# A change to a kernel

A Trainium2 kernel in raw Bass. Each change is traced through the code before it is run; then its result is given, and at the end why.

## The inputs

From the reference program:

~~~python
D_MODEL = 1024
BATCH = 1
SEQ = 256
DEPTH = 2
N_A_LAYERS = DEPTH // 2
N_B_LAYERS = DEPTH - N_A_LAYERS
Q_BLOCK = 128
NEG_INF = -1e30
NORM_EPS = 1e-6
NSA_HEADS = 16
NSA_GROUPS = 4
NSA_HPG = NSA_HEADS // NSA_GROUPS
NSA_DH = 64
CMP_BLOCK = 32
CMP_STRIDE = 16
CMP_HIDDEN = 256
SLC_BLOCK = 64
SLC_TOP = 16
WINDOW = 512
FORCE_SCORE = 1e4
NSA_IN_WIDTH = NSA_HEADS * NSA_DH + 6 * NSA_GROUPS * NSA_DH + 3 * NSA_HEADS
MLA_HEADS = 8
QK_NOPE = 128
QK_ROPE = 64
MLA_V = 128
Q_LORA = 384
KV_LORA = 256
ROPE_THETA = 10000.0
FFN_HIDDEN = -(-8 * D_MODEL // (3 * 256)) * 256
_gather_bg = jax.vmap(jax.vmap(lambda src, idx: src[idx]))
N_MIXERS = 2
D_FF = 2816
CONV_WIDTH = 31
N_HEADS = 8
HEAD_DIM = 64
QK_WIDTH = N_HEADS * 2 * HEAD_DIM
V_WIDTH = N_HEADS * 2 * HEAD_DIM
RMS_EPS = 1e-6
SUBLN_EPS = 1e-5
LN_EPS = 1e-5
N_CONV_LAYERS = (DEPTH + 1) // 2
N_ATTN_LAYERS = DEPTH // 2
_drawn_inputs = setup_inputs
def setup_inputs(seed=0):
    out = dict(first_inputs(seed))
    for name, value in second_inputs(seed + 1).items():
        if name != "x":
            out[name + "_2"] = value
    return out
def setup_inputs(seed=0):
    import zlib
    import numpy as np
    out = dict(_drawn_inputs(seed))
    spreads = {}
    factors = {'a_attn_norm': 3.271,
     'a_q_norm': 7.081,
     'a_kcmp_norm': 8.0,
     'a_kslc_norm': 8.0,
     'a_kwin_norm': 8.0,
     'a_cmp_pos_k': 8.0,
     'a_cmp_pos_v': 4.598,
     'a_cmp_k_b1': 8.0,
     'a_cmp_v_b1': 8.0,
     'kv_norm': 7.716,
     'kv_c_norm': 7.987,
     'kv_k_norm': 8.0,
     'b_attn_norm': 8.0,
     'b_q_a_norm': 8.0,
     'b_q_norm': 8.0,
     'conv_b_pw1_2': 21.299,
     'conv_ln_b_2': 22.686,
     'attn_lambda_q1_2': 30.94,
     'attn_subln_g_2': 21.968,
     'ffn_norm_pre_2': 6.706,
     'ffn_norm_post_2': 8.0,
     'mix_norm_pre_2': 4.996,
     'mix_norm_post_2': 6.871,
     'conv_b_dw_2': 8.0,
     'conv_ln_g_2': 8.0,
     'conv_b_pw2_2': 8.0,
     'attn_lambda_q2_2': 8.0,
     'attn_lambda_k2_2': 8.0}
    for name, (base, spread) in spreads.items():
        noise = np.random.default_rng([zlib.crc32(name.encode()), seed]).standard_normal(out[name].shape)
        drawn = base * np.exp(spread * noise) if base else spread * noise
        out[name] = jnp.asarray(drawn.astype(out[name].dtype))
    for name, factor in factors.items():
        out[name] = (out[name] * factor).astype(out[name].dtype)
    return out
~~~

## The kernel

This version passes the check below. Parts that the changes do not touch are left out, as marked.

~~~python
from contextlib import ExitStack
import numpy as np
import concourse.bass as bass
from concourse import mybir
ALU = mybir.AluOpType
ACT = mybir.ActivationFunctionType
F32 = mybir.dt.float32
F32R = mybir.dt.float32r
AX = mybir.AxisListType.X
P = 128
T = 256
NT = T // P
D = 1024
DC = D // P
EPS = 1e-6
LN_EPS = 1e-5
# ... lines 17 to 37 left out
AHEAD = 5
BEHIND = 3
H3 = 8
# ... lines 41 to 46 stand in the diff
U_QKV, U_WO, U_F6, U_END = 141, 149, 152, 174
UNITS = U_END + 2
COLS = [("attn_norm", 8), ("kv_norm", 8), ("b_attn_norm", 8), ("ffn_norm", 16), ("ffn_pre", 32),
# ... lines 50 to 57 left out
NCOLS = _at
# ... lines 59 to 61 left out
for _n, _w in (("ident", 128), ("ones", 128), ("causal", 512), ("mask", 512), ("dist", 512),
# ... lines 63 to 94 left out
        before = max([last.get(b, -1) for row in banks for b in row])
# ... lines 96 to 141 left out
def build(nc, stream, cols_d, rows_d, wide_d, taps_d, x_d, const_d, out_d):
    ctx = ExitStack()
    with ctx:
        def sb(name, shape, dt=F32):
            return ctx.enter_context(nc.sbuf_tensor(name, shape, dt))
        def sem(name):
            return ctx.enter_context(nc.semaphore(name))
        raw = sb("raw", [P, 2, UNIT])
        whi = sb("whi", [P, 2, UNIT], F32R)
        wlo = sb("wlo", [P, 2, UNIT], F32R)
        x = sb("x", [P, NT, D])
        xn = sb("xn", [P, NT, D])
        hthi = sb("hthi", [P, DC, T], F32R)
        htlo = sb("htlo", [P, DC, T], F32R)
# ... lines 156 to 158 left out
        hidhi = sb("hidhi", [P, 2, T], F32R)
        hidlo = sb("hidlo", [P, 2, T], F32R)
        wide = sb("wide", [P, 2, D])
        cols = sb("cols", [P, NCOLS])
# ... lines 163 to 174 left out
        lam = sb("lam", [P, 8])
# ... lines 176 to 178 left out
        bank = [ctx.enter_context(nc.psum_tensor(f"bank{i}", [P, 512], F32)) for i in range(8)]
        acc, tp, gub = bank[0:4], bank[4:6], bank[6:8]
        ident = const[:, KO["ident"]:KO["ident"] + P]
        ones = const[:, KO["ones"]:KO["ones"] + P]
        def col(name, i=0):
            return cols[:, CO[name] + i:CO[name] + i + 1]
# ... lines 185 to 191 left out
        conv_c = proj[:, 2304:4352].rearrange("p (c n) -> p c n", c=8)
        conv_s = proj[:, 4352:6400].rearrange("p (c n) -> p c n", c=8)
        conv_r = proj[:, 6400:6912].rearrange("p (c n) -> p c n", c=2)
        tap_w = {c: (tr[:, 2048 + 1024 * (c - BY_DVE):3072 + 1024 * (c - BY_DVE)] if c < 7 else att[:, 0:1024])
                 .rearrange("p (g q n) -> p g q n", g=STACK, q=SHIFTS) for c in range(BY_DVE, 8)}
        stacked = [v.rearrange("p (g n) -> p g n", g=STACK) for v in (
# ... lines 198 to 204 stand in the diff
        sq1 = att[:, 0:NT * 24 * 64].rearrange("p (t n) -> p t n", t=NT)
        blk = tr[:, 6144:6144 + 1920]
        kd = tr[:, 6144:8192].rearrange("p (t g d n) -> p t g d n", t=NT, g=8, d=2)
# ... lines 208 to 216 left out
        blkhi = hthi[:, :, :].rearrange("p c n -> p (c n)")[:, 0:1920]
        blklo = htlo[:, :, :].rearrange("p c n -> p (c n)")[:, 0:1920]
# ... lines 219 to 229 left out
        junk = [proj[:, 2304 + i * PITCH:2304 + (i + 1) * PITCH] for i in range(6)]
# ... lines 231 to 234 left out
        s_sc = att[:, 0:1024].rearrange("p (i b n) -> p i b n", i=2, b=2)
        s_pr = att[:, 1024:2048].rearrange("p (i b n) -> p i b n", i=2, b=2)
# ... lines 237 to 242 stand in the diff
        s_hia, s_hib = sem("hi_a_done"), sem("hi_b_done")
        s_loa, s_lob = sem("lo_a_done"), sem("lo_b_done")
        s_usea, s_useb = sem("piece_a_used"), sem("piece_b_used")
        s_act, s_dve = sem("act_own"), sem("dve_own")
        s_x = sem("x_updated")
        s_std, s_rs = sem("std_done"), sem("rstd_done")
        s_gu, s_cgu = sem("gate_up_scaled"), sem("pw1_scaled")
        s_fin = sem("ffn_bank_finished")
        s_tr = sem("transposed")
        s_tf = [sem("transpose_bank_taken_0"), sem("transpose_bank_taken_1")]
        s_thi = sem("operand_hi_done")
        s_eva, s_evd = sem("step_taken_by_act"), sem("step_taken_by_dve")
        s_silu, s_hf, s_hh, s_hid = sem("silu_done"), sem("hidden_full"), sem("hidden_hi"), sem("hidden_done")
        s_fg = sem("gained_output_ready")
        s_half = sem("first_tile_done")
        s_sco, s_bia, s_exp, s_prob = sem("scores_done"), sem("scores_biased"), sem("exp_done"), sem("probs_done")
        s_pv = sem("values_summed")
        s_oh, s_ol, s_od = sem("output_hi_done"), sem("output_lo_done"), sem("output_taken")
        s_pss, s_phs = sem("post_square_summed"), sem("post_halves_added")
        s_pw, s_sig, s_glu = sem("pw1_gate_done"), sem("sigmoid_done"), sem("glu_done")
        s_out = sem("stored")
        s_tap, s_gtd = sem("tap_weights_loaded"), sem("gated_stored")
        s_stk = [sem(f"stacked_{i}") for i in range(SLOTS)]
        s_dw, s_cc = sem("chunk_convolved"), sem("chunk_biased")
        ev = {name: sem(name) for name in (
            "blk_ready", "sq1_ready", "ss1_ready", "qn_ready", "kd_ready",
            "hx_ready", "vz_ready", "gelu_in", "gelu_sig", "gelu_ready", "w2_done", "kcd_ready",
# ... lines 270 to 276 stand in the diff
        def pw1_ready(eng, u, m, c):
            if m == 0:
                eng.wait_ge(s_pw, sum(1 for w in PW1 for mm, q in enumerate(w) if mm == 0 and q % 2 and q <= 2 * c + 1))
            elif m == 1:
                eng.wait_ge(s_usea, u + 1)
            else:
                eng.wait_ge(s_useb, u + 1)
# ... lines 284 to 292 stand in the diff
            sp.dma_start(const[:, P:], const_d[:, P:NKEEP]).then_inc(s_ldk, 16)
            sp.dma_start(rows[:, :], rows_d[0].partition_broadcast(P)).then_inc(s_ldr, 16)
            sp.dma_start(biasc, const_d[:, NKEEP:NCONST]).then_inc(s_ldbc, 16)
            with sp.Fori(1, UNITS // 2) as i:
                for j in range(2):
                    sp.wait_ge(s_loa, i * 2 + (j - 1))
                    sp.dma_start(raw[:, j, 0:UA], stream[i * 2 + j, :, 0:UA]).then_inc(s_lda[j], 16)
                    sp.wait_ge(s_lob, i * 2 + (j - 1))
                    sp.dma_start(raw[:, j, UA:UNIT], stream[i * 2 + j, :, UA:UNIT]).then_inc(s_ldb[j], 16)
            for j in range(2):
                sp.wait_ge(s_lda[j], 16 * (UNITS // 2))
                sp.wait_ge(s_ldb[j], 16 * (UNITS // 2))
            for j in range(2):
                sp.wait_ge(s_x, 4 * UPDATES - 2 + 2 * j)
                sl = slice(j * 512, (j + 1) * 512)
                sp.dma_start(out_d.rearrange("(t p) n -> p t n", p=P)[:, :, sl], x[:, :, sl]).then_inc(s_out, 16)
            sp.wait_ge(s_out, 32)
        @block.gpsimd
        def _(pool):
# ... lines 312 to 317 left out
            for n in range(7):
                if n == 0:
                    pool.wait_ge(ev["cm1"], 1)
                if n == 2:
                    pool.wait_ge(s_ol, 16)
                    pool.wait_ge(s_x, 12)
# ... lines 324 to 349 left out
        def _(act):
            n = dict(own=0, thi=0)
            def own(ins):
                n["own"] += 1
                ins.then_inc(s_act, 1)
                act.wait_ge(s_act, n["own"])
            def hi_a(u, i=0):
                s = u % 2
                act.wait_ge(s_lda[s], i * 16 + 16 * (u // 2 + 1))
                if u >= 2:
                    act.wait_ge(s_usea, i * 2 + (u - 1))
                nc.scalar.activation(whi[:, s, 0:UA], raw[:, s, 0:UA], ACT.Copy).then_inc(s_hia, 1)
            def hi_b(u, i=0):
# ... lines 363 to 366 left out
                nc.scalar.activation(whi[:, s, UA:UNIT], raw[:, s, UA:UNIT], ACT.Copy).then_inc(s_hib, 1)
            def step(u, dst=None, m=None, first=False):
# ... lines 369 to 372 left out
                if dst is not None:
# ... lines 374 to 377 left out
                    for j, (c, w) in enumerate(STEPS[u][2]):
                        ins = nc.scalar.activation(dst(0, u, c, w), acc[banks[0][j]][:, 0:w], ACT.Copy,
                                                   scale=1.0 if m is None else rs[:, NORM:NORM + 1])
                    ins.then_inc(s_eva, 1)
            def evict(u, dst, m):
# ... lines 383 to 385 left out
                for j, (c, w) in enumerate(STEPS[u][2]):
                    ins = nc.scalar.activation(dst(0, u, c, w), acc[banks[0][j]][:, 0:w], ACT.Copy, scale=rs[:, NORM:NORM + 1])
                ins.then_inc(s_eva, 1)
            def sqrt_table():
                nc.scalar.activation(lam[:, 6:7], ident[:, 0:1], ACT.Sqrt)
            def sqrt(name, cnt, dim, eps, at=0):
                if RSTD[name] >= 1:
                    act.wait_ge(s_rs, RSTD[name])
                r = GJ if name == "kcmp" else P
                nc.scalar.activation(std[0:r, at:at + cnt], ss[0:r, at:at + cnt], ACT.Sqrt,
                                     scale=1.0 / dim, bias=eps).then_inc(s_std, 1)
# ... lines 397 to 415 stand in the diff
                                                   scale=1.0 if gain is None else gain)
                    ins.then_inc(s_thi, 1)
            def ffn(fi, m):
                f = FUNITS[fi]
                def chunk(j, i=0, first=False):
                    if first:
                        norm(m)
                    else:
                        hi_a(f + j + 1, i)
                    hi_b(f + j, i)
                    act.wait_ge(s_gu, i * 2 + (FC * fi + j + 1))
                    nc.scalar.activation(sg[:, j, :], gu[:, j, 0:T], ACT.Silu).then_inc(s_silu, 1)
# ... lines 428 to 461 left out
            def attention(kind, besides={}):
                base, cnt = ITEM0[kind], NITEM[kind]
                def post(i):
                    g = base + i
                    if kind == "nsa" and i % 4 == 3:
                        act.wait_ge(s_pv, g + 1)
                        nc.scalar.activation(hthi[:, i // 4, :], gub[(i // 4) % 2][:, 0:T], ACT.Copy).then_inc(s_oh, 1)
                    if kind == "mla":
                        act.wait_ge(s_pv, g + 1)
                        nc.scalar.activation(hthi[:, i, :], gub[i % 2][:, 0:T], ACT.Copy).then_inc(s_oh, 1)
# ... lines 472 to 482 left out
                for i in range(cnt + LAG):
# ... lines 484 to 486 left out
                    if i < cnt:
                        act.wait_ge(s_bia, g + 1)
                        act.wait_ge(s_tr, item_round(kind, i - 2) + 1 if i >= 2 else RD[kind])
                        for b in range(2):
                            nk = {"nsa": P * (i % 2 + 1), "mla": P * (b + 1), "diff": T}[kind]
                            ins = nc.scalar.activation(s_pr[:, g % 2, b, 0:nk], s_sc[:, g % 2, b, 0:nk], ACT.Exp,
                                                       scale=1.0 if kind == "nsa" else -1.0,
                                                       bias=nmax[:, g % 2, b:b + 1],
                                                       accum_out=lsum[:, g % 2, b:b + 1])
                        ins.then_inc(s_exp, 1)
                    if 1 <= i <= cnt:
# ... lines 498 to 500 left out
                        if g >= 2:
                            act.wait_ge(s_pv, g - 1)
# ... lines 503 to 512 stand in the diff
                    r = RD["kcvc"] + 1
                    act.wait_ge(s_tr, r + 1)
                    for b in range(2):
                        src = tp[r % 2][64 * b:64 * b + 64, :].rearrange("p (a n) -> p a n", a=2)
                        nc.scalar.activation(kc2[0:64, 1, :, b, :], src, ACT.Copy)
                        ins = nc.scalar.activation(kc2[64:128, 1, :, b, 0:T - 1], src[:, :, 1:T], ACT.Copy)
                    ins.then_inc(s_tf[r % 2], 1)
            hi_b(U_CMP)
            hi_a(U_CMP + 1)
            act.wait_ge(s_evd, plan[U_IN + 6][3])
            act.wait_ge(s_eva, plan[U_IN + 6][2])
# ... lines 524 to 530 left out
            hi_a(U_CMP + 2)
            hi_b(U_CMP + 2)
            for v in range(2):
                act.wait_ge(s_usea, U_CMP + 2 + v)
                act.wait_ge(ev["ss1_ready"], 1)
                ins = nc.scalar.activation(hx[:, v * T:(v + 1) * T], acc[2 + v][0:GJ, 0:CMP_HIDDEN], ACT.Copy)
# ... lines 537 to 540 left out
            for q in range(4):
                ins = nc.scalar.activation(att[:, q * GJ:(q + 1) * GJ], tp[r % 2][:, q * GJ:(q + 1) * GJ], ACT.Identity,
                                           bias=col("b1", q))
# ... lines 544 to 598 left out
            operand("op_bq", [(c, col("b_attn_norm", c)) for c in range(DC)], U_KVA + 1,
                    after_first=lambda: evict(U_KVA, lambda t, u, c, w: kva[:, t, c:c + w], 2))
# ... lines 601 to 657 left out
            for r in range(4):
                rr = RD["k2"] + r
                act.wait_ge(s_tr, rr + 1)
                nc.scalar.activation(kT2[:, 2 * r:2 * r + 2, :], tp[rr % 2][:, :].rearrange("p (a n) -> p a n", a=2),
                                     ACT.Copy, scale=col("knope")).then_inc(s_tf[rr % 2], 1)
            for r in range(2):
                rr = RD["kpe"] + r
                act.wait_ge(s_tr, rr + 1)
                nc.scalar.activation(kpT[:, 2 * r:2 * r + 2, :], tp[rr % 2][:, :].rearrange("p (a n) -> p a n", a=2),
                                     ACT.Copy).then_inc(s_tf[rr % 2], 1)
# ... lines 668 to 679 left out
            operand("op_conv", [(c, col("mix_pre", c)) for c in range(DC)], U_PW1)
            def biased(c):
                act.wait_ge(s_dw, c - BY_DVE + 1)
                nc.scalar.activation(conv_c[:, c, :], conv_bank[c], ACT.Identity, bias=col("b_dw", c)).then_inc(s_cc, 1)
            for w, chunks in enumerate(PW1):
                u = U_PW1 + w
                hi_b(u)
                hi_a(u + 1)
                if w == 0:
                    norm(5)
                for q in chunks:
                    if q % 2:
                        c = q // 2
                        act.wait_ge(s_cgu, c + 1)
                        nc.scalar.activation(sg[:, c % 2, :], gu[:, c % 2, T:2 * T], ACT.Sigmoid,
                                             bias=col("b_pw1", 8 + c)).then_inc(s_sig, 1)
# ... lines 696 to 698 left out
                biased(c)
            for q in range(4):
                act.wait_ge(ev["centred"], q + 1)
# ... lines 702 to 709 stand in the diff
                for c in (2 * q, 2 * q + 1):
                    ins = nc.scalar.activation(conv_s[:, c, :], conv_c[:, c, :], ACT.Silu, scale=col("ln_g", c),
                                               bias=col("ln_b", c))
                own(ins)
                h = slice(2 * q, 2 * q + 2)
                nc.scalar.activation(hthi[:, h, :], conv_s[:, h, :], ACT.Copy).then_inc(ev["conv_hi"], 1)
            mixer_out(U_PW2)
            post_mixer(1)
            operand("op_f4", [(c, col("ffn_pre", 8 + c)) for c in range(DC)], U_F4)
            ffn(3, 6)
            hi_a(U_F5 + 1)
            post_ffn(2, U_F4)
            operand("op_f5", [(c, col("ffn_pre", 16 + c)) for c in range(DC)], U_F5)
            ffn(4, 7)
            post_ffn(3, U_F5)
            operand("op_qkv", [(c, col("mix_pre", 8 + c)) for c in range(DC)], U_QKV)
# ... lines 726 to 735 left out
            for u in range(U_QKV, U_QKV + 8):
                step(u, lambda t, u, c, w: p3[:, t, (u - U_QKV) * PITCH + c:(u - U_QKV) * PITCH + c + w], 8, u == U_QKV)
                if u == U_QKV + 1:
                    act.wait_ge(ev["lam_sum"], 1)
                    nc.scalar.activation(lam[:, 2:4], lam[:, 0:2], ACT.Exp).then_inc(ev["lam_exp"], 1)
# ... lines 741 to 752 left out
        def _(pe):
# ... lines 754 to 760 left out
            def busy(cnt, of=hthi, out=gub[1]):
                for _ in range(cnt):
                    nc.tensor.matmul(out[:, 0:T], of[:, 0, 0:P], of[:, 1, :], start=True, stop=True)
            def rounds(name, cnt, per, blocks, first=0, spare=0):
                for q in range(cnt):
                    r = RD[name] + first + q
                    bank_free(r)
                    for j, (rows_out, width, src) in enumerate(blocks(q)):
                        ins = nc.tensor.transpose(tp[r % 2][0:rows_out, j * per:j * per + width], src,
                                                  const[0:width, KO["ident"]:KO["ident"] + width])
                    ins.then_inc(s_tr, 1)
                    busy(spare)
            def operand(name, src, nchunks):
                rounds(name, (nchunks + 1) // 2, P,
                       lambda q: [(P, P, src(t, 2 * q + j)) for j in range(min(2, nchunks - 2 * q)) for t in range(NT)])
            def operand_ahead(name, src, there, spare=(0, 0)):
# ... lines 777 to 785 left out
                busy(spare[0], hidhi)
                one(0)
                one(1)
                busy(spare[1], hidhi)
                return ready
            def x_operand(name, m):
                def there(q):
# ... lines 793 to 799 stand in the diff
                r = RD[name]
                pe.wait_ge(s_rs, RSTD[f"n{m}"] + 1)
                bank_free(r)
                for t in range(NT):
                    ins = nc.tensor.matmul(tp[r % 2][:, t * P:(t + 1) * P],
                                           rs[:, NORM + t:NORM + t + 1].to_broadcast([P, P]), ident, start=True, stop=True)
# ... lines 806 to 810 left out
            def step(u, k0=0, ready=None):
                kk, pitch, pieces = STEPS[u]
                s, end = u % 2, pieces[-1][0] + pieces[-1][1]
                banks, before, _, _ = plan[u]
# ... lines 815 to 823 stand in the diff
                        pe.wait_ge(s_lob, u + 1)
                        b_ready = True
                    for t in range(NT):
                        for j, (c, w) in enumerate(pieces):
                            sl = slice(k * pitch + c, k * pitch + c + w)
                            lhs = slice(t * P, (t + 1) * P)
                            ins = mm3(acc[banks[t][j]][:, 0:w], hthi[:, k0 + k, lhs], htlo[:, k0 + k, lhs],
                                      whi[:, s, sl], wlo[:, s, sl], k == 0, k == kk - 1)
                    if (k + 1) * pitch >= UA and not used_a:
# ... lines 833 to 835 left out
            def step_by_tile(u, hi, lo, k0):
# ... lines 837 to 839 left out
                pe.wait_ge(s_loa, u + 1)
# ... lines 841 to 856 left out
            def gate_up_first(f, ready):
                s = f % 2
                pe.wait_ge(s_loa, f + 1)
                for k in range(DC):
                    ready(k)
                    for half in range(2):
                        out, at = gub[0][:, half * T:(half + 1) * T], half * 1024 + k * P
                        nc.tensor.matmul(out, whi[:, s, at:at + P], hthi[:, k, :], start=k == half == 0, stop=False,
                                         skip_group_check=True)
                        nc.tensor.matmul(out, whi[:, s, at:at + P], htlo[:, k, :], start=False, stop=False,
                                         skip_group_check=True)
                        ins = nc.tensor.matmul(out, wlo[:, s, at:at + P], hthi[:, k, :], start=False, stop=k == DC - 1,
                                               skip_group_check=True)
                ins.then_inc(s_usea, 1)
            def gate_up(f, c, i=0, halfway=None):
                s, b = (f + c) % 2, c % 2
                pe.wait_ge(s_loa, i * 2 + (f + c + 1))
# ... lines 874 to 881 left out
            def down(f, fi, c, i=0, start=False, stop=False):
# ... lines 883 to 885 left out
                for j in range(2):
                    for t in range(NT):
                        lhs, sl = slice(t * P, (t + 1) * P), slice(UA + j * 512, UA + (j + 1) * 512)
                        nc.tensor.matmul(acc[2 * t + j][:, :], hidhi[:, b, lhs], whi[:, s, sl], start=start, stop=False,
                                         skip_group_check=True)
                        nc.tensor.matmul(acc[2 * t + j][:, :], hidhi[:, b, lhs], wlo[:, s, sl], start=False, stop=False,
                                         skip_group_check=True)
# ... lines 893 to 908 left out
            def down_prev(f, fi, i):
# ... lines 910 to 912 left out
                for t in range(NT):
                    for j in range(2):
                        lhs, sl = slice(t * P, (t + 1) * P), slice(UA + j * 512, UA + (j + 1) * 512)
                        for a, w in ((hidhi, whi), (hidhi, wlo), (hidlo, whi)):
                            ins = nc.tensor.matmul(acc[2 * t + j][:, :], a[:, 1, lhs], w[:, s, sl], start=False, stop=False,
                                                   skip_group_check=True)
# ... lines 919 to 999 left out
            pe.wait_ge(s_ldi, 16)
# ... lines 1001 to 1003 left out
            pe.wait_ge(s_eva, plan[U_IN + 3][2])
            pe.wait_ge(s_evd, plan[U_IN + 3][3])
# ... lines 1006 to 1011 left out
            for w in range(3):
                u = U_CMP + w
                s = u % 2
                for m in range(12 if w < 2 else 8):
                    e = 12 * w + m
                    v = e // 16
                    if m == 0:
                        pe.wait_ge(s_loa, u + 1)
# ... lines 1020 to 1135 left out
            for w, chunks in enumerate(PW1):
                u = U_PW1 + w
                s = u % 2
                pe.wait_ge(s_loa, u + 1)
                for m, q in enumerate(chunks):
# ... lines 1141 to 1144 left out
                    for k in range(DC):
# ... lines 1146 to 1148 left out
                        ins = mm3(gub[(q // 2) % 2][:, (q % 2) * T:(q % 2 + 1) * T], whi[:, s, at:at + P],
                                  wlo[:, s, at:at + P], hthi[:, k, :], htlo[:, k, :], k == 0, k == DC - 1)
                        if len(chunks) == 2 and m == 1 and k == 0:
# ... lines 1152 to 1169 left out
            mean_of(range(4, 6))
            convolve(7)
            mean_of(range(6, 8)).then_inc(ev["mean_done"], 1)
# ... lines 1173 to 1181 stand in the diff
            ffn(3, 6)
            ffn(4, 7)
            step(U_QKV, ready=x_operand("op_qkv", 8))
# ... lines 1185 to 1196 left out
            busy(24, hidhi, acc[3])
# ... lines 1198 to 1203 left out
        def _(dve):
            n = dict(own=0)
            V = nc.vector
            def own(ins):
                n["own"] += 1
                ins.then_inc(s_dve, 1)
                dve.wait_ge(s_dve, n["own"])
            def lo_a(u, i=0):
                s = u % 2
                dve.wait_ge(s_hia, i * 2 + (u + 1))
                V.tensor_tensor(wlo[:, s, 0:UA], raw[:, s, 0:UA], whi[:, s, 0:UA].bitcast(F32), ALU.subtract)\
                    .then_inc(s_loa, 1)
# ... lines 1216 to 1241 left out
            def add_steps(first):
                for u in range(first, first + 3):
                    step(u)
                    a, w = (u - first) * PITCH, STEPS[u][2][0][1]
                    for t in range(NT):
                        ins = V.tensor_tensor(x[:, t, a:a + w], x[:, t, a:a + w], acc[plan[u][0][t][0]][:, 0:w], ALU.add)
                        if u == first + 2:
                            ins.then_inc(s_x, 2)
                    if u < first + 2:
                        ins.then_inc(s_evd, 1)
            def rstd(name, cnt, r=P, at=0):
                dve.wait_ge(s_std, RSTD[name] + 1)
                V.reciprocal(rs[0:r, at:at + cnt], std[0:r, at:at + cnt]).then_inc(s_rs, 1)
# ... lines 1255 to 1258 left out
            def copied_rows(name):
                r = RD[name]
# ... lines 1261 to 1271 stand in the diff
                                                     scalar=gain, in1=hi[:, dst, :].bitcast(F32),
                                                     op0=ALU.mult, op1=ALU.subtract)
                    ins.then_inc(s_tf[r % 2], 1)
            both = rb[:, :].unsqueeze(1).to_broadcast([P, 2, T])
            def ffn(fi, m):
                f = FUNITS[fi]
                def chunk(j, i=0, first=False):
                    lo_a(f + j + 1, i)
# ... lines 1280 to 1291 left out
                    V.tensor_copy(hidhi[:, j, :], hidf[:, j, :]).then_inc(s_hh, 1)
                    dve.wait_ge(s_hh, i * 2 + (FC * fi + j + 1))
                    V.tensor_tensor(hidlo[:, j, :], hidf[:, j, :], hidhi[:, j, :].bitcast(F32), ALU.subtract)\
# ... lines 1295 to 1300 left out
            def add_ffn(f):
                for j in range(2):
                    for t in range(NT):
# ... lines 1304 to 1308 left out
                        V.tensor_tensor(x[:, t, sl], x[:, t, sl], acc[2 * t + j][:, :], ALU.add).then_inc(s_x, 1)
            def post_ffn(k, row):
# ... lines 1311 to 1329 left out
                for j in range(2):
                    for t in range(NT):
                        add_scaled(t, slice(j * 512, (j + 1) * 512)).then_inc(s_x, 1)
# ... lines 1333 to 1335 left out
            def add_first_half(k):
                for q in range(2):
# ... lines 1338 to 1340 left out
                    ins.then_inc(s_x, 1)
            def add_second_half(k):
                dve.wait_ge(s_fg, POST_BASE[k] + POST_PIECES[k])
                for t in range(NT):
                    add_scaled(t, slice(512, 1024)).then_inc(s_x, 1)
# ... lines 1346 to 1373 left out
            def attention(kind, besides={}):
                base, cnt = ITEM0[kind], NITEM[kind]
                def bias(i):
# ... lines 1377 to 1403 left out
                def probs(i):
# ... lines 1405 to 1419 left out
                    else:
                        own(V.scalar_tensor_tensor(out=pw[:, s, at + 2:at + 3], in0=pw[:, s, at + 1:at + 2], scalar=lam[:, 4:5],
# ... lines 1422 to 1425 left out
                def post(i):
                    if kind == "nsa" and i % 4 == 3:
                        c = i // 4
                        dve.wait_ge(s_oh, c + 1)
                        V.tensor_tensor(htlo[:, c, :], gub[c % 2][:, 0:T], hthi[:, c, :].bitcast(F32), ALU.subtract)\
                            .then_inc(s_ol, 1)
                    if kind == "mla":
                        dve.wait_ge(s_oh, 8 + i + 1)
                        V.tensor_tensor(htlo[:, i, :], gub[i % 2][:, 0:T], hthi[:, i, :].bitcast(F32), ALU.subtract)\
                            .then_inc(s_ol, 1)
                for i in range(cnt + LAG):
                    if i < cnt:
                        bias(i)
                    if 1 <= i <= cnt:
                        probs(i - 1)
                    if i in besides:
# ... lines 1442 to 1450 stand in the diff
                    for half in range(2):
                        src = kc2[:, v, :, :, :].rearrange("p a b n -> p (a b) n").rearrange("p g (j c r) -> p g j c r", c=8, r=2)
                        src = src[:, :, half:half + NCMP, :, 0].rearrange("p g j c -> p c g j")
                        at = (v * 16 + half * 8) * GJ
                        pos = cols[:, CO["pos"] + v * 16 + half * 8:CO["pos"] + v * 16 + half * 8 + 8]
                        ins = V.tensor_tensor(blk[:, at:at + 8 * GJ].rearrange("p (c g j) -> p c g j", c=8, g=G1), src,
                                              pos.unsqueeze(2).unsqueeze(3).to_broadcast([P, 8, G1, NCMP]), ALU.add)
                own(ins)
            for u in range(U_IN, U_IN + 7):
                step(u, lambda t, u, c, w: p1[:, t, (u - U_IN) * PITCH + c:(u - U_IN) * PITCH + c + w], 0, u == U_IN,
                     blocks if u == U_IN + 5 else None)
                if u == U_IN + 4:
                    r = RD["kcvc"]
                    dve.wait_ge(s_tr, r + 1)
                    for b in range(2):
                        src = tp[r % 2][64 * b:64 * b + 64, :].rearrange("p (a n) -> p a n", a=2)
# ... lines 1467 to 1470 left out
            for v in range(2):
                h = slice(v * 16 * GJ, (v + 1) * 16 * GJ)
                own(V.tensor_copy(blkhi[:, h], blk[:, h]))
                V.tensor_tensor(blklo[:, h], blk[:, h], blkhi[:, h].bitcast(F32), ALU.subtract).then_inc(ev["blk_ready"], 1)
# ... lines 1475 to 1502 left out
            for r in range(4):
                rr = RD["q1"] + r
                dve.wait_ge(s_tr, rr + 1)
                V.tensor_scalar(qT[:, 2 * r:2 * r + 2, :], tp[rr % 2][:, :].rearrange("p (a n) -> p a n", a=2),
                                col("q_norm"), DH ** -0.5, ALU.mult, ALU.mult).then_inc(s_tf[rr % 2], 1)
# ... lines 1508 to 1630 left out
            for r in range(4):
                rr = RD["q2"] + r
                dve.wait_ge(s_tr, rr + 1)
                V.tensor_scalar(qT[:, 2 * r:2 * r + 2, :], tp[rr % 2][:, :].rearrange("p (a n) -> p a n", a=2),
                                col("qnope"), None, ALU.mult).then_inc(s_tf[rr % 2], 1)
# ... lines 1636 to 1666 left out
            for w, chunks in enumerate(PW1):
                u = U_PW1 + w
                lo_b(u)
                lo_a(u + 1)
                if w == 0:
                    norm_rows("r_conv", 5)
                for m, q in enumerate(chunks):
                    if q % 2:
# ... lines 1675 to 1679 left out
                        V.scalar_tensor_tensor(out=conv_u[:, c, PAD:PAD + T], in0=gu[:, c % 2, 0:T], scalar=col("b_pw1", c),
# ... lines 1681 to 1686 left out
            dve.wait_ge(ev["mean_done"], 1)
            mean = mean_bank.unsqueeze(1).to_broadcast([P, 2, T])
            for q in range(4):
# ... lines 1690 to 1701 stand in the diff
                    dve.wait_ge(ev["conv_hi"], q)
                    V.tensor_tensor(htlo[:, h, :], conv_s[:, h, :], hthi[:, h, :].bitcast(F32), ALU.subtract)\
                        .then_inc(ev["conv_lo"], 1)
            dve.wait_ge(s_ldw[1], 16)
            mixer_out(U_PW2, 1, 2, lambda sl: wide[:, 1, sl])
            operand("op_f4", [(c, col("ffn_pre", 8 + c)) for c in range(DC)], lambda: add_second_half(1))
            ffn(3, 6)
            post_ffn(2, 3)
            operand("op_f5", [(c, col("ffn_pre", 16 + c)) for c in range(DC)], lambda: add_second_half(2))
            ffn(4, 7)
            post_ffn(3, 4)
            operand("op_qkv", [(c, col("mix_pre", 8 + c)) for c in range(DC)], lambda: add_second_half(3))
            lv = rows[:, RO["lambda"]:RO["lambda"] + 256].rearrange("p (a b n) -> p a b n", a=2, b=2)
            own(V.tensor_tensor(lamt[:, :].rearrange("p (a n) -> p a n", a=2), lv[:, :, 0, :], lv[:, :, 1, :], ALU.mult))
            V.tensor_reduce(lam[:, 0:2], lamt[:, :].rearrange("p (a n) -> p a n", a=2), AX, ALU.add).then_inc(ev["lam_sum"], 1)
            def q3_copies(first):
                for r in (first, first + 1):
                    rr = RD["q3"] + r
                    dve.wait_ge(s_tr, rr + 1)
                    for j in range(2):
                        ins = V.tensor_scalar(qT[:, 2 * r + j, :], tp[rr % 2][:, j * T:(j + 1) * T],
# ... lines 1723 to 1746 left out
def chunks(w, pitch=None):
# ... lines 1748 to 1864 left out
~~~

## The check

Each version is built for the chip and then run in the instruction-level simulator with its race detector on. The run must end, and the outputs must be finite and agree with the reference within bounds. A version can fail by a data race, a semaphore race, a deadlock, NaN or inf, wrong values, a read of memory that it has not written, or a refusal by the build. The simulator fills memory that was never written with NaN and refuses most reads of bytes that still belong to an earlier tile. The race detector takes semaphore waits and drains, with what follows from them, as order. Queue order serves between TensorE's matmuls and transposes, except in the row-tile case below; on another engine it does not order a compute instruction's write after an earlier compute instruction's read, whatever the distance. It also counts as data races, when nothing orders them, two engines on one PSUM bank and 32-partition quadrant, reads included; two matmuls from different row tiles of one tiling mode into one bank and quadrant; and two Pool instructions in which different Q7 cores both read or both write the same 16 partitions, the cores being counted from each operand's start partition. A wait on an engine's compute instruction covers its earlier compute instructions. Most reads of SBUF or PSUM bytes last written under another tensor's name are refused, padding included.

## Change 1, to the kernel above

~~~diff
--- before.py
+++ after.py
@@ -41,6 +41,7 @@
 LAMBDA_INIT = 0.8 - 0.6 * float(np.exp(-0.3))
 UNIT, UA = 3072, 2048
 PITCH = UNIT // DC
+U0 = 2 * PITCH
 U_IN, U_CMP, U_OUT, U_F1 = 0, 7, 10, 13
 U_KVA, U_QA, U_KVB, U_QB, U_MO, U_F2 = 35, 36, 37, 39, 41, 44
 U_F3, U_PW1, U_PW2, U_F4, U_F5 = 66, 88, 94, 97, 119
@@ -198,7 +199,7 @@
             xn[:, :, :].rearrange("p t n -> p (t n)")[:, 0:STACK * UPITCH], proj[:, 4352:4352 + STACK * UPITCH], att[:, 1024:1024 + STACK * UPITCH])]
         gated = nc.dram_tensor("gated", (8, P, UPITCH), F32, kind="Internal").ap()
         conv_bank = {c: acc[(c - BY_DVE) % 4][:, (c - BY_DVE) // 4 * T:((c - BY_DVE) // 4 + 1) * T] for c in range(BY_DVE, 8)}
-        mean_bank, var_bank = tp[0][:, 0:T], tp[1][:, 0:T]
+        mean_bank, var_cols, root_bank = tp[0][:, 0:T], tp[1][:, 0:NT], tp[0][:, T:2 * T]
         diff_o = proj[:, 0:NT * D].rearrange("p (t n) -> p t n", t=NT)
         qT = tr[:, 0:2048].rearrange("p (c n) -> p c n", c=8)
         kz = tr[:, 2048:6144].rearrange("p (m g n) -> p m g n", m=2, g=8)
@@ -237,6 +238,8 @@
         s_pt = att[:, 2048:3072].rearrange("p (i n) -> p i n", i=2)
         s_ldx, s_ldc, s_ldk, s_ldr = sem("x_loaded"), sem("cols_loaded"), sem("const_loaded"), sem("rows_loaded")
         s_ldi, s_ldbc = sem("identity_loaded"), sem("compressed_bias_loaded")
+        s_ldn, s_ld0 = sem("first_gain_loaded"), sem("first_rows_loaded")
+        s_hi0, s_lo0 = sem("first_rows_hi"), sem("first_rows_lo")
         s_lda = [sem("piece_a_loaded_0"), sem("piece_a_loaded_1")]
         s_ldb = [sem("piece_b_loaded_0"), sem("piece_b_loaded_1")]
         s_ldw = [sem("wide_loaded_0"), sem("wide_loaded_1")]
@@ -270,7 +273,7 @@
             "gates_ready", "cs0", "cs1", "cm0", "cm1", "ce0", "ce1", "cp0", "cp1", "kz_zeroed",
             "ckv_ready", "qa_ready", "k2_sq", "k2_ss", "q2_sq", "q2_ss", "k2n_ready", "q2n_ready", "kpe_ready",
             "qpe_ready", "conv_early", "mean_done", "centred", "sq_ready", "var_done",
-            "conv_std", "lny_ready", "conv_hi", "conv_lo",
+            "conv_std", "conv_rstd", "conv_rows", "lny_ready", "conv_hi", "conv_lo",
             "lam_sum", "lam_exp", "sub_ready")}
         plan = projection_plan()
         block = ctx.enter_context(nc.Block())
@@ -284,9 +287,12 @@
         @block.sync
         def _(sp):
             sp.dma_start(const[:, 0:P], const_d[:, 0:P]).then_inc(s_ldi, 16)
-            sp.dma_start(x[:, :, :], x_d.rearrange("(t p) n -> p t n", p=P)).then_inc(s_ldx, 16)
-            sp.dma_start(raw[:, 0, 0:UA], stream[0, :, 0:UA]).then_inc(s_lda[0], 16)
-            sp.dma_start(cols[:, :], cols_d).then_inc(s_ldc, 16)
+            sp.dma_start(cols[:, 0:DC], cols_d[:, 0:DC]).then_inc(s_ldn, 16)
+            sp.dma_start(x[:, :, 0:512], x_d.rearrange("(t p) n -> p t n", p=P)[:, :, 0:512]).then_inc(s_ldx, 16)
+            sp.dma_start(raw[:, 0, 0:U0], stream[0, :, 0:U0]).then_inc(s_ld0, 16)
+            sp.dma_start(x[:, :, 512:], x_d.rearrange("(t p) n -> p t n", p=P)[:, :, 512:]).then_inc(s_ldx, 16)
+            sp.dma_start(raw[:, 0, U0:UA], stream[0, :, U0:UA]).then_inc(s_lda[0], 16)
+            sp.dma_start(cols[:, DC:], cols_d[:, DC:]).then_inc(s_ldc, 16)
             sp.dma_start(raw[:, 0, UA:UNIT], stream[0, :, UA:UNIT]).then_inc(s_ldb[0], 16)
             sp.dma_start(raw[:, 1, 0:UA], stream[1, :, 0:UA]).then_inc(s_lda[1], 16)
             sp.dma_start(raw[:, 1, UA:UNIT], stream[1, :, UA:UNIT]).then_inc(s_ldb[1], 16)
@@ -397,19 +403,21 @@
             def norm(m):
                 for t in range(NT):
                     if m == 0:
-                        act.wait_ge(s_ldx, 16)
+                        act.wait_ge(s_ldx, 32)
                     else:
                         act.wait_ge(s_x, 4 * m + t - 1)
                     ins = nc.scalar.activation(xn[:, t, :], x[:, t, :], ACT.Square, accum_out=ss[:, NORM + t:NORM + t + 1])
                 own(ins)
                 sqrt(f"n{m}", 2, D, EPS, NORM)
-            def operand(name, chunks, free, after_first=None, out=hthi):
+            def operand(name, chunks, free, after_first=None, out=hthi, between={}):
                 if free:
                     act.wait_ge(s_useb, free)
                 for a in range(0, len(chunks), 2):
                     r = RD[name] + a // 2
                     if a == 2 and after_first is not None:
                         after_first()
+                    if a in between:
+                        between[a]()
                     act.wait_ge(s_tr, r + 1)
                     for j, (dst, gain) in enumerate(chunks[a:a + 2]):
                         ins = nc.scalar.activation(out[:, dst, :], tp[r % 2][:, j * T:(j + 1) * T], ACT.Copy,
@@ -503,10 +511,16 @@
                         nc.scalar.activation(s_pt[:, g % 2, 0:w], tp[r % 2][:, 0:w], ACT.Copy).then_inc(s_tf[r % 2], 1)
                     if i in besides:
                         besides[i]()
-            hi_a(0)
+            def first_rows():
+                act.wait_ge(s_ld0, 16)
+                nc.scalar.activation(whi[:, 0, 0:U0], raw[:, 0, 0:U0], ACT.Copy).then_inc(s_hi0, 1)
+                act.wait_ge(s_ldn, 16)
+                act.wait_ge(s_ldi, 16)
+            def further_rows():
+                act.wait_ge(s_lda[0], 16)
+                nc.scalar.activation(whi[:, 0, U0:UA], raw[:, 0, U0:UA], ACT.Copy).then_inc(s_hia, 1)
+            operand("op_attn", [(c, col("attn_norm", c)) for c in range(DC)], 0, between={0: first_rows, 4: further_rows})
             act.wait_ge(s_ldc, 16)
-            act.wait_ge(s_ldi, 16)
-            operand("op_attn", [(c, col("attn_norm", c)) for c in range(DC)], 0)
             for u in range(U_IN, U_IN + 7):
                 step(u, lambda t, u, c, w: p1[:, t, (u - U_IN) * PITCH + c:(u - U_IN) * PITCH + c + w], 0, u == U_IN)
                 if u == U_IN + 4:
@@ -702,8 +716,8 @@
                 h = slice(2 * q, 2 * q + 2)
                 nc.scalar.activation(conv_s[:, h, :], conv_c[:, h, :], ACT.Square).then_inc(ev["sq_ready"], 1)
             act.wait_ge(ev["var_done"], 1)
-            nc.scalar.activation(conv_r[:, 0, :], var_bank, ACT.Sqrt, bias=LN_EPS)\
-                .then_inc(ev["conv_std"], 1)
+            nc.scalar.activation(conv_r[:, 0, 0:NT], var_cols, ACT.Sqrt, bias=LN_EPS).then_inc(ev["conv_std"], 1)
+            nc.scalar.activation(lam[:, 6:7], ident[:, 0:1], ACT.Silu)
             act.wait_ge(s_useb, U_PW2)
             for q in range(4):
                 act.wait_ge(ev["lny_ready"], q + 1)
@@ -793,7 +807,7 @@
                     if m in AFTER_POST:
                         pe.wait_ge(s_x, 4 * m - 3 + (0, 1, 3, 3)[q])
                     elif q % 2 == 0:
-                        pe.wait_ge(s_x, 4 * m - 2 + q) if m else pe.wait_ge(s_ldx, 16)
+                        pe.wait_ge(s_x, 4 * m - 2 + q) if m else pe.wait_ge(s_ldx, 16 + 8 * q)
                 return operand_ahead(name, lambda t, c: x[:, t, c * P:(c + 1) * P], there,
                                      (18, 10) if m in AFTER_POST else (0, 0))
             def norm_rows(name, m):
@@ -815,9 +829,14 @@
                 if before >= 0:
                     pe.wait_ge(s_eva, plan[before][2])
                     pe.wait_ge(s_evd, plan[before][3])
-                pe.wait_ge(s_loa, u + 1)
+                if u == U_IN:
+                    pe.wait_ge(s_lo0, 1)
+                else:
+                    pe.wait_ge(s_loa, u + 1)
                 used_a = b_ready = False
                 for k in range(kk):
+                    if u == U_IN and k == 2:
+                        pe.wait_ge(s_loa, 1)
                     if ready is not None:
                         ready(k)
                     if k * pitch + end > UA and not b_ready:
@@ -1173,9 +1192,17 @@
             for c in range(8):
                 if c % 2 == 0:
                     pe.wait_ge(ev["sq_ready"], c // 2 + 1)
-                ins = nc.tensor.matmul(var_bank, ones, conv_s[:, c, :], start=c == 0, stop=c == 7)
+                for t in range(NT):
+                    ins = nc.tensor.matmul(var_cols[:, t:t + 1], conv_s[:, c, t * P:(t + 1) * P], ones[:, 0:1],
+                                           start=c == t == 0, stop=c == 7, skip_group_check=True)
             ins.then_inc(ev["var_done"], 1)
-            busy(40, hidhi)
+            busy(4, hidhi)
+            pe.wait_ge(ev["conv_rstd"], 1)
+            for t in range(NT):
+                ins = nc.tensor.matmul(root_bank[:, t * P:(t + 1) * P], conv_r[:, 1, t:t + 1].to_broadcast([P, P]), ident,
+                                       start=True, stop=True)
+            ins.then_inc(ev["conv_rows"], 1)
+            busy(20, hidhi)
             step(U_PW2, ready=lambda k: pe.wait_ge(ev["conv_lo"], k // 2 + 1) if k % 2 == 0 else None)
             for u in range(U_PW2 + 1, U_PW2 + 3):
                 step(u)
@@ -1261,11 +1288,13 @@
                 dve.wait_ge(s_tr, r + 1)
                 V.tensor_copy(rb[:, :], tp[r % 2][:, 0:T]).then_inc(s_tf[r % 2], 1)
                 dve.wait_ge(s_tf[r % 2], r // 2 + 1)
-            def operand(name, chunks, after_first=None, hi=hthi, lo=htlo):
+            def operand(name, chunks, after_first=None, hi=hthi, lo=htlo, between={}):
                 for a in range(0, len(chunks), 2):
                     r = RD[name] + a // 2
                     if a == 2 and after_first is not None:
                         after_first()
+                    if a in between:
+                        between[a]()
                     dve.wait_ge(s_thi, OPN[name] + a // 2 + 1)
                     for j, (dst, gain) in enumerate(chunks[a:a + 2]):
                         ins = V.scalar_tensor_tensor(out=lo[:, dst, :], in0=tp[r % 2][:, j * T:(j + 1) * T],
@@ -1442,9 +1471,15 @@
                         besides[i]()
                     if i >= LAG:
                         post(i - LAG)
-            lo_a(0)
+            def first_rows():
+                dve.wait_ge(s_hi0, 1)
+                V.tensor_tensor(wlo[:, 0, 0:U0], raw[:, 0, 0:U0], whi[:, 0, 0:U0].bitcast(F32), ALU.subtract).then_inc(s_lo0, 1)
+                dve.wait_ge(s_ldn, 16)
+            def further_rows():
+                dve.wait_ge(s_hia, 1)
+                V.tensor_tensor(wlo[:, 0, U0:UA], raw[:, 0, U0:UA], whi[:, 0, U0:UA].bitcast(F32), ALU.subtract).then_inc(s_loa, 1)
+            operand("op_attn", [(c, col("attn_norm", c)) for c in range(DC)], between={0: first_rows, 4: further_rows})
             dve.wait_ge(s_ldc, 16)
-            operand("op_attn", [(c, col("attn_norm", c)) for c in range(DC)])
             def blocks():
                 dve.wait_ge(s_tf[(RD["kcvc"] + 1) % 2], (RD["kcvc"] + 1) // 2 + 1)
                 for v in range(2):
@@ -1690,12 +1725,13 @@
                 h = slice(2 * q, 2 * q + 2)
                 V.tensor_tensor(conv_c[:, h, :], conv_c[:, h, :], mean, ALU.subtract).then_inc(ev["centred"], 1)
             dve.wait_ge(ev["conv_std"], 1)
-            own(V.reciprocal(conv_r[:, 1, :], conv_r[:, 0, :]))
+            V.reciprocal(conv_r[:, 1, 0:NT], conv_r[:, 0, 0:NT]).then_inc(ev["conv_rstd"], 1)
             dve.wait_ge(ev["centred"], 4)
+            dve.wait_ge(ev["conv_rows"], 1)
             for q in range(5):
                 if q < 4:
                     h = slice(2 * q, 2 * q + 2)
-                    V.tensor_tensor(conv_c[:, h, :], conv_c[:, h, :], conv_r[:, 1, :].unsqueeze(1).to_broadcast([P, 2, T]),
+                    V.tensor_tensor(conv_c[:, h, :], conv_c[:, h, :], root_bank.unsqueeze(1).to_broadcast([P, 2, T]),
                                     ALU.mult).then_inc(ev["lny_ready"], 1)
                 if q >= 1:
                     h = slice(2 * q - 2, 2 * q)
~~~

### Trace

1. The hunks in the diff's order.
- `U0 = 2 * PITCH` = 768: the first two k rows of unit 0.
- `var_cols` = `tp[1][:, 0:2]`; `root_bank` = `tp[0][:, 256:512]`.
- New semaphores `s_ldn`, `s_ld0`, `s_hi0`, `s_lo0`.
- New events `conv_rstd`, `conv_rows`.
- SP: `cols` split at column 8, `x` split at column 512 with both halves on `s_ldx`, `raw[:, 0, 0:UA]` split at 768 over `s_ld0` and `s_lda[0]`.
- ACT: `norm(0)` waits for 32; `operand` takes `between`; `first_rows` and `further_rows` replace `hi_a(0)`.
- ACT: square root over 2 columns, then a Silu into `lam[:, 6:7]`.
- PE: the x wait becomes `16 + 8 * q`; `step(U_IN)` waits on `s_lo0`, and on `s_loa` at k = 2; variance goes to columns, then two broadcast matmuls into `root_bank`.
- DVE: the matching `between`, a 2-column reciprocal, and a multiply that reads `root_bank`.

2. Weight split. SP writes `raw[:, 0, 0:768]` with `s_ld0` and `raw[:, 0, 768:2048]` with `s_lda[0]`. ACT waits `s_ld0` 16, writes `whi[:, 0, 0:768]` and raises `s_hi0`. DVE waits `s_hi0` 1, writes `wlo` and raises `s_lo0`. At a = 4 ACT waits `s_lda[0]` 16 and raises `s_hia` to 1; DVE then raises `s_loa` to 1. With `PITCH` = 384, k = 0 covers columns 0:384, k = 1 covers 384:768, and k = 2 starts at 768, if the pitch in `STEPS[0]` is 384 (that table is left out). The PE wait at k = 2 stands before those matmuls. The totals of `s_hia` and `s_loa` stay as they were.

3. Does the refill of slot 0 race? The loop with i = 1, j = 0 waits `s_loa` >= 1 before it writes `raw[:, 0, 0:UA]`. That increment follows DVE's read of 768:2048 and covers DVE's earlier instruction on 0:768. ACT's reads are ordered before it by `s_hi0` and `s_hia`. The next increment of `s_lda[0]` is therefore also after the wait for 16. Closed.

4. Can `between` deadlock? ACT at a = 4 runs `further_rows` before `act.wait_ge(s_tr, r + 1)` for round 2, so it needs only the load and rounds 0 and 1. DVE at a = 4 needs `s_hia` before its wait on `s_thi`. PE at k = 2 waits `s_loa` 1 ahead of `ready(2)`, and the chain to it does not use round 2. Rounds 0 and 1 are issued by `one(0)` and `one(1)` in advance. No cycle appears.

5. Column constants. `COLS` begins with `("attn_norm", 8)`, so the gains are columns 0:8, exactly the `s_ldn` piece, provided the offsets start at 0 (the initialising line is left out). ACT and DVE both wait `s_ldn` before the first gain. Both wait `s_ldc` after the operand, before their other columns. ACT still waits `s_ldi`, needed by `sqrt_table`.

6. Split of x. SP issues, with no wait anywhere between them:
`sp.dma_start(x[:, :, 0:512], ...).then_inc(s_ldx, 16)`, then the `s_ld0` load, then `sp.dma_start(x[:, :, 512:], ...).then_inc(s_ldx, 16)`.
PE waits `pe.wait_ge(s_ldx, 16 + 8 * q)` for even q: 16 at q = 0, 32 at q = 2. Round 0 reads chunks 0 and 1 and round 1 reads chunks 2 and 3, all in columns 0:512. Round 2 starts at column 512. As byte ranges the plan is right.

7. Is `s_ldx` >= 16 evidence that the first half has landed? Two DMAs in flight share the semaphore. The DMA page of the Trainium skill says completion is not FIFO per issuing engine. It also says that, with two DMAs in flight on one semaphore, a wait for the first's count can pass on increments of the second, and advises one semaphore per in-flight slot. Here 10 increments of the first and 6 of the second, or all 16 of the second, satisfy the wait at 16. The intervening `s_ld0` load has no wait and orders nothing. PE's identity wait `s_ldi` 16 concerns another DMA. The wait is thus one that different increments can meet, and `x[:, :, 0:512]` could be transposed before it is written.

8. Do neighbouring waits repair this? `norm(0)` waits for 32, which only both full counts reach, but ACT gets there in the first step, after PE's transposes. `s_out` also has two DMAs, waited at 32 only, so it lacks this fault. `s_lda[0]` has its second DMA gated by `s_loa`. The `s_ldx` wait for 16 has no such gate.

9. Variance. `start=c == t == 0` is true only at c = 0, t = 0. That start clears the bits of `tp[1]`; t = 1 at c = 0 finds its column clear and overwrites, and later chunks add. Each output is 128 tokens by 1 column, the ones column contracted over channels. All later matmuls have start false, so no partial sum is lost. `var_done` is on the last one.

10. Root path. ACT reads `var_cols` after `var_done` and raises `conv_std`. DVE waits for it, writes `conv_r[:, 1, 0:2]` and raises `conv_rstd`; PE waits for that. Each matmul of `root_bank` gives out[m, n] = rstd[n], as the norm rows code does. Could PE writing `tp[0]` collide with DVE's mean subtraction in the same bank? The reciprocal's increment comes after the four subtractions on DVE and covers them. DVE reads `root_bank` only after `conv_rows`. PE meanwhile runs `busy(20, hidhi)` into `gub[1]`, another bank. The multiply has one PSUM input and one SBUF input, which is legal.

11. Reuse. `step(U_PW2)` waits `conv_lo` through 4 before its last chunks, covering DVE's reads of `tp[0]` ahead of later transposes. ACT overwrites `conv_s` after `lny_ready`, itself after `conv_rows` and so after the variance matmuls. The Silu writes `lam[:, 6:7]`, where the printed lines show no reader and DVE uses other columns.

12. Weighing. The convolution rewrite and the weight split are ordered. The fault is the early wait for 16 on `s_ldx`, shared by two unordered loads and met by PE's first transposes. It is structural rather than dependent on rare timing, and it is a semaphore race before any data consequence. The forecast is that the detector refuses this wait; the remaining doubt is whether it treats loads from one queue as ordered increments.

Verdict before the run: it fails with a semaphore race (chance of passing: 15 in 100).

### Result

The version failed with a semaphore race.

~~~text
SemaphoreRace: PE (I-1849) waits for semaphore $100 x_loaded >= 16, which can be met by SP (I-54) (incremented it to 16) and also by SP (I-56) (incremented it to 32): on hardware the wait may pass after either.
~~~

## Trying a fix

Step 7 found this fault: PE's wait (I-1849) for `x_loaded` >= 16 can be met by either x load, I-54 or I-56, both on `s_ldx`. Each half needs its own semaphore; `norm(0)` must then wait for both. `s_out` is waited only at its full 32.

~~~diff
--- before.py
+++ after.py
@@ -240,4 +240,5 @@
         s_ldi, s_ldbc = sem("identity_loaded"), sem("compressed_bias_loaded")
         s_ldn, s_ld0 = sem("first_gain_loaded"), sem("first_rows_loaded")
+        s_ldx2 = sem("x_second_half_loaded")
         s_hi0, s_lo0 = sem("first_rows_hi"), sem("first_rows_lo")
         s_lda = [sem("piece_a_loaded_0"), sem("piece_a_loaded_1")]
@@ -291,5 +292,5 @@
             sp.dma_start(x[:, :, 0:512], x_d.rearrange("(t p) n -> p t n", p=P)[:, :, 0:512]).then_inc(s_ldx, 16)
             sp.dma_start(raw[:, 0, 0:U0], stream[0, :, 0:U0]).then_inc(s_ld0, 16)
-            sp.dma_start(x[:, :, 512:], x_d.rearrange("(t p) n -> p t n", p=P)[:, :, 512:]).then_inc(s_ldx, 16)
+            sp.dma_start(x[:, :, 512:], x_d.rearrange("(t p) n -> p t n", p=P)[:, :, 512:]).then_inc(s_ldx2, 16)
             sp.dma_start(raw[:, 0, U0:UA], stream[0, :, U0:UA]).then_inc(s_lda[0], 16)
             sp.dma_start(cols[:, DC:], cols_d[:, DC:]).then_inc(s_ldc, 16)
@@ -404,5 +405,6 @@
                 for t in range(NT):
                     if m == 0:
-                        act.wait_ge(s_ldx, 32)
+                        act.wait_ge(s_ldx, 16)
+                        act.wait_ge(s_ldx2, 16)
                     else:
                         act.wait_ge(s_x, 4 * m + t - 1)
@@ -808,5 +810,5 @@
                         pe.wait_ge(s_x, 4 * m - 3 + (0, 1, 3, 3)[q])
                     elif q % 2 == 0:
-                        pe.wait_ge(s_x, 4 * m - 2 + q) if m else pe.wait_ge(s_ldx, 16 + 8 * q)
+                        pe.wait_ge(s_x, 4 * m - 2 + q) if m else pe.wait_ge(s_ldx if q == 0 else s_ldx2, 16)
                 return operand_ahead(name, lambda t, c: x[:, t, c * P:(c + 1) * P], there,
                                      (18, 10) if m in AFTER_POST else (0, 0))
~~~

Each x semaphore now receives one load of 16, so every wait at 16 has a single cause: PE waits for the first half at q = 0 and for the second at q = 2, and `norm(0)` waits for both. One more semaphore is taken, with the total unprinted. A left-out wait on `s_ldx` would now cover only half, and the convolution part has not yet been checked by a full run. A pass is likely. Chance of passing: 82 in 100.

The patched version passed the check.

The pass confirms that PE's early wait is now unambiguous and that one more semaphore fits. The run took in the left-out lines as well, so no left-out wait on `s_ldx` made the check fail; the patched version was not run on a chip. The patch cures the fault: each x count belongs to one load, and PE still starts on the first half before the second is waited for. It gives up one semaphore and no overlap. The printed lines show no other place to mend.

## Why change 1 failed

For a wait for at least a count, an increment it did not count, but which could meet the wait in place of one that it counted, is safe only if it is ordered after the wait or after the increments that were counted. The second load's increments were neither. The Trainium skill's DMA page gives the ground: completion is not FIFO per issuing engine. Before the change a single x load raised `s_ldx`.

By the same page a chip could be harmed: PE's first transposes may read parts of `x[:, :, 0:512]` that have not landed. That was not run on a chip.

The trace in hindsight. The forecast before the run was right. Step 7 decided it; step 6 had noted that SP waits for nothing between the two loads. The refill of slot 0 waits for `s_loa` >= 1, which keeps `s_lda[0]` clear, as step 8 says.

The result settles step 12's doubt about loads from one queue: the detector does not take them as ordered increments. The pass of the patched version, which keeps the weight split and the variance columns, agrees with steps 2 to 5 and 9 to 11 in the simulator only. Steps 2, 4 and 5 rested partly on left-out lines: `STEPS`, `operand_ahead` and the column offsets.

To carry over. When one load is split in two so that a consumer can start on the first part, check that no wait takes the partial count of a semaphore both loads raise, unless the second load is ordered after that wait or after the first load's completion; issue order on one DMA queue does not make that count mean the first load.
